# A change to a kernel

A Trainium2 kernel in raw Bass. Each change is traced through the code before it is run; then its result is given, and at the end why.

## The inputs

From the reference program:

~~~python
D_MODEL = 1024
BATCH = 1
SEQ = 256
DEPTH = 2
D_NSA = 512
D_LRU = 512
D_CONV = 512
D_MIX = D_NSA + D_LRU + D_CONV
HEAD_DIM = 64
N_HEADS = D_NSA // HEAD_DIM
N_KV = 2
N_REP = N_HEADS // N_KV
KV_W = N_KV * HEAD_DIM
L_CMP = 32
S_CMP = 16
CMP_HIDDEN = 256
L_SLC = 64
K_SEL = 16
WINDOW = 512
Q_BLOCK = 128
N_BRANCH = 3
ROPE_THETA = 10000.0
LRU_BLOCKS = 8
LRU_BLOCK_W = D_LRU // LRU_BLOCKS
LRU_CONV = 4
LRU_C = 8.0
CONV_K = 31
EPS = 1e-6
NEG = -1e30
FORCE = 1e4
COL_SIZES = (D_NSA, KV_W, KV_W, KV_W, KV_W, KV_W, KV_W, N_HEADS * N_BRANCH,
             D_NSA, D_LRU, D_LRU, D_CONV, D_CONV, D_CONV)
N_IN = D_NSA * 2 + KV_W * 6 + N_HEADS * N_BRANCH + D_LRU * 2 + D_CONV * 3
DEPTH_2 = 1
GRID_W = 64
CTX_LEN = 256
N_MOD = 6
MLA_HEADS = 4
MLA_Q_RANK = 256
MLA_KV_RANK = 128
MLA_NOPE = 128
MLA_ROPE = 64
MLA_V = 128
MLA_QK = MLA_NOPE + MLA_ROPE
ROPE_AXIS = MLA_ROPE // 2
ROPE_BASE = 10000.0
ML_HEADS = 4
ML_QK = 64
ML_V = 128
ML_CHUNK = 64
CONV_W = 3
PEER_HEADS = 8
def setup_inputs(seed=0):
    out = dict(first_inputs(seed))
    for name, value in second_inputs(seed + 1).items():
        if name != "x":
            out[name + "_2"] = value
    return out
def setup_inputs(seed=0):
    import zlib
    import numpy as np
    out = dict(_drawn_inputs(seed))
    spreads = {}
    factors = {'norm_g': 3.872,
     'b_gate': 8.0,
     'cmp_pos': 8.0,
     'lru_b_a': 8.0,
     'lru_b_i': 8.0,
     'conv_dw_b': 3.957,
     'conv_ln_g': 6.725,
     'conv_ln_b': 7.409,
     'final_g': 2.676,
     'b_ada_2': 5.685,
     'g_norm1_2': 8.0,
     'g_cq_2': 8.0,
     'g_ckv_2': 8.0,
     'g_qn_2': 8.0,
     'g_kn_2': 8.0,
     'b_igate_2': 64.0,
     'g_mlstm_2': 64.0,
     'g_norm2_2': 29.051}
    for name, (base, spread) in spreads.items():
        noise = np.random.default_rng([zlib.crc32(name.encode()), seed]).standard_normal(out[name].shape)
        drawn = base * np.exp(spread * noise) if base else spread * noise
        out[name] = __import__('jax').numpy.asarray(drawn.astype(out[name].dtype))
    for name, factor in factors.items():
        out[name] = (out[name] * factor).astype(out[name].dtype)
    return out
~~~

## The kernel

This version passes the check below. Parts that the changes do not touch are left out, as marked.

~~~python
from contextlib import ExitStack
import numpy as np
import concourse.bass as bass
from concourse import mybir
F32 = mybir.dt.float32
I32 = mybir.dt.int32
U32 = mybir.dt.uint32
ALU = mybir.AluOpType
ACT = mybir.ActivationFunctionType
AX = mybir.AxisListType
MUL, ADD, SUB, MAX, MIN = ALU.mult, ALU.add, ALU.subtract, ALU.max, ALU.min
P = 128
# ... lines 13 to 22 left out
FT = WIDE // P
NCMP, CMP_PAD, L_CMP, S_CMP, CMP_HID = 15, 16, 32, 16, 256
# ... lines 25 to 32 left out
ML_H, ML_QK, ML_V = 4, 64, 128
# ... lines 34 to 38 left out
TILES = 2 * NT
SIDE = 32
PEER_H, N_KEYS, TOPK = 8, 128, 16
SLOTS = PEER_H * TOPK
# ... lines 43 to 45 left out
def constants():
    p, f = np.arange(P)[:, None], np.arange(P)[None, :]
    t = np.arange(T).reshape(NT, P)
    n = np.arange(CMP_PAD)
    parts = {}
    parts["ident"] = np.eye(P)
    parts["zeros"] = np.zeros((P, P))
    parts["lower"] = np.where(f <= p, 0.0, NEG)
    parts["upper"] = np.where(f >= p, 0.0, NEG)
    ok = (n[None, None] < NCMP) & (n[None, None] * S_CMP + L_CMP - 1 <= t.T[:, :, None])
    parts["cmp_neg"] = np.where(ok, 0.0, NEG).reshape(P, -1)
    parts["cmp_one"] = ok.astype(float).reshape(P, -1)
    parts["blocks"] = (np.arange(P)[:, None] // CMP_PAD == np.arange(HEADS)[None]).astype(float)
    inv = (np.float32(10000.0) ** (-np.arange(0, HD, 2, dtype=np.float32) / np.float32(HD)))
    parts["inv_freq"] = np.broadcast_to(inv, (P, HD // 2))
    half = ROPE2 // 4
    inv2 = np.float32(10000.0) ** (-np.arange(half, dtype=np.float32) * np.float32(2.0 / (2 * half)))
    ang = np.stack([(t // 64).T, (t % 64).T], -1).astype(np.float32)[..., None] * inv2
    parts["cos2"] = np.cos(ang).reshape(P, -1)
    parts["sin2"] = np.sin(ang).reshape(P, -1)
    parts["fold"] = (np.arange(P)[:, None] % SIDE == np.arange(SIDE)[None]).astype(float)
    parts["iota"] = np.broadcast_to(np.arange(TOPK), (P, TOPK))
    parts["ones"] = np.ones((P, P))
    at, where = 0, {}
    for name, a in parts.items():
        where[name] = (at, at + a.shape[1])
        at += a.shape[1]
    return np.concatenate(list(parts.values()), 1).astype(np.float32), where
# ... lines 74 to 96 left out
class Events:
# ... lines 98 to 105 left out
    def tell(self, ins, name, *key, by=1):
        sem = self.sem(name)
        ins.then_inc(sem, by)
# ... lines 109 to 115 left out
    def at(self, name, *key):
        return self.sem(name), self.counted[(name, *key)] if self.counted else 1
class Runs:
    def __init__(self, events, engine, name):
        self.events, self.engine, self.name = events, engine, name
        self.newest, self.met = None, {}
    def wait_ge(self, sem, value):
        if self.met.get(sem.name, 0) < value:
            self.engine.wait_ge(sem, value)
            self.met[sem.name] = value
# ... lines 126 to 128 left out
    def mark(self, ins, tell=None):
        self.newest = self.events.tell(ins, *(tell or (self.name,)))
        return self.newest
class Tensor(Runs):
    def mm(self, out, lhsT, rhs, start=True, stop=True, tell=None, **kw):
        ins = self.engine.matmul(out, lhsT, rhs, start=start, stop=stop, **kw)
        if tell:
            self.mark(ins, tell)
    def turn(self, out, a, ident, tell=None):
        ins = self.engine.transpose(out, a, ident)
        if tell:
            self.mark(ins, tell)
class Vector(Runs):
    def tt(self, out, a, b, op, tell=None, settled=True):
# ... lines 143 to 145 left out
    def ts(self, out, a, s1, op0, s2=None, op1=None, tell=None, settled=True):
        if settled:
            self.settle()
        if s2 is None:
            return self.mark(self.engine.tensor_scalar(out, a, s1, None, op0), tell)
        return self.mark(self.engine.tensor_scalar(out, a, s1, s2, op0, op1), tell)
    def stt(self, out, a, s, b, op0, op1, tell=None, settled=True):
# ... lines 153 to 155 left out
    def copy(self, out, a, tell=None, settled=True):
# ... lines 157 to 159 left out
    def inverse(self, out, a, tell=None):
        self.settle()
        return self.mark(self.engine.reciprocal(out, a), tell)
    def total(self, out, a, op, tell=None):
        self.settle()
        return self.mark(self.engine.tensor_reduce(out, a, AX.X, op), tell)
    def fill(self, out, value, tell=None):
        return self.mark(self.engine.memset(out, value), tell)
    def scan(self, out, a, b, init, op0, op1, tell=None, settled=True):
# ... lines 169 to 171 left out
    def with_total(self, out, a, b, scale, init, op0, op1, total, tell=None):
        self.settle()
        return self.mark(self.engine.tensor_tensor_reduce(out, a, b, scale, init, op0, op1, total), tell)
class Scalar(Runs):
    def f(self, out, a, func, tell=None, settled=True, **kw):
        if settled:
            self.settle()
        return self.mark(self.engine.activation(out, a, func, **kw), tell)
    def copy(self, out, a, tell=None):
# ... lines 181 to 183 left out
    def tt(self, out, a, b, op, tell=None):
        self.settle()
        return self.mark(self.engine.tensor_tensor(out, a, b, op), tell)
    def copy(self, out, a, tell=None):
        self.settle()
        return self.mark(self.engine.tensor_copy(out, a), tell)
class Sync(Runs):
    def load(self, out, in_, *tell, **kw):
        self.events.tell(self.engine.dma_start(out, in_, **kw), *tell, by=16)
class Banks:
# ... lines 194 to 199 left out
    def take(self, *key):
# ... lines 201 to 205 left out
        self.events.table[("bank of", *key)] = bank
# ... lines 207 to 210 left out
    def where(self, key):
        return self.events.table[("bank of", *key)]
# ... lines 213 to 222 left out
        self.at = ev.at
# ... lines 224 to 241 left out
def condition_memory(nc, stack):
    def tile(name, shape, dt=F32):
        return stack.enter_context(nc.sbuf_tensor("cond_" + name, shape, dt))[:]
    return {name: tile(name, shape) for name, shape in (
        ("rows", [R_END, P]), ("vec", [P, R_END]), ("sT", [P, KT, SIDE]), ("mod", [P, 48, 2]), ("mod_rows", [P, 512]), ("scale1", [P, 2, KT]),
        ("block", [P, 3, NT, 3]))}
def first_memory(nc, stack, cond):
# ... lines 249 to 251 left out
    for name, shape in (
# ... lines 253 to 256 left out
            ("r1", [P, WIDE // 2]), ("r2", [P, WIDE // 2]), ("rows", [N_ROWS, WIDE]), ("w2", [P, 2, 2, HD]),
# ... lines 258 to 292 left out
def weight(m, l, name):
# ... lines 294 to 316 left out
    for half in range(2):
# ... lines 318 to 344 left out
    act.f(root, inverse, ACT.Sqrt, tell=("block_root", name, tt))
def block_normed(c, block, x, name, tt):
# ... lines 347 to 354 left out
    else:
        src, to = (block["ctx"], block["ctx"]) if name == "ctx" else (x, block["xn"])
        dve.ts(to[:, tt, :], src[:, tt, :], root, MUL, tell=("block_normed", name, tt))
def block_turned(c, block, K, name, tt):
    c.pe.wait_ge(*c.at("block_normed", name, tt))
    for half in range(2):
# ... lines 361 to 371 left out
def block_filled(c, block, name, tt):
    dve, cond = c.dve, c.cond
    to, a = (block["hT_ctx"], 1) if name == "ctx" else (block["hT"], 0)
    for half in range(2):
        dve.wait_ge(*c.full("blockT", name, tt, half))
        for k in range(4):
            kt = 4 * half + k
            dve.ts(to[:, kt, tt * P:tt * P + P], c.banks.tile("blockT", name, tt, half)[:, k * P:k * P + P],
# ... lines 380 to 392 left out
def first_tensor(c, m, block, K, l):
    pe, at, take, filled = c.pe, c.at, c.banks.take, c.banks.filled
    ident, hT, mixT, cond = K["ident"], m["hT"], m["mixT"], m["cond"]
    qT, kT, vr, S, PT, O = m["qT"], m["kT"], m["vr"], m["S"], m["PT"], c.held
    def by_feature(name, ch):
        view, landed = weight(m, l, name)
# ... lines 399 to 404 left out
    def by_token(name, tt, n=WIDE, l=l):
        view, landed = weight(m, l, name)
# ... lines 407 to 421 left out
    for ch in range(FT):
        pe.turn(bank[:, ch * N_ROWS:(ch + 1) * N_ROWS], m["rows"][:, ch * P:ch * P + P], ident[0:N_ROWS, 0:N_ROWS],
# ... lines 424 to 428 left out
    if l == 0:
        bank = take("cond_vec")
        pe.wait_ge(*at("cond_rows_in", "conv"))
        pe.turn(bank[:, 0:R_END], cond["rows"], ident[0:R_END, 0:R_END], tell=filled("cond_vec"))
# ... lines 433 to 469 left out
    def compress(b):
        view, landed = weight(m, l, f"cmp{b}")
# ... lines 472 to 481 left out
        for half in range(2):
# ... lines 483 to 495 left out
        for half in range(2):
# ... lines 497 to 512 left out
    def turned(u, qt):
        bank = take("turned", l, u)
        pe.wait_ge(*at("weights_of_head", l, u))
        for b in range(2):
            for kt in range(qt + 1):
                to = (b * (qt + 1) + kt) * P
                pe.turn(bank[:, to:to + P], S[:, 2 * (u % IN_FLIGHT) + b, kt * P:kt * P + P], ident,
# ... lines 520 to 524 left out
    def values(u, qt, i, g):
# ... lines 526 to 531 left out
        for b in range(2):
            for kt in range(qt + 1):
                of = (b * (qt + 1) + kt) * P
                pe.mm(O[1 + b][:, h * HD:h * HD + HD], PT[:, u % 3, of:of + P], vr[:, 1 + b, kt, g * HD:g * HD + HD],
# ... lines 536 to 555 left out
    def pointwise(ch):
        view, landed = weight(m, l, "pw2")
# ... lines 558 to 564 left out
    def mix_out(key, parts, tt, n):
        bank = take(key, l, tt, n)
        for i in parts:
            view, landed = weight(m, l, f"out{i}")
# ... lines 569 to 573 left out
    def modulation(j):
        view, landed = weight(m, l, "ada" + "ABCD"[j])
# ... lines 576 to 666 left out
def load_weights(c, m, A, l, name):
    sp = c.sp
    order = [(l0, w) for l0 in range(DEPTH) for w in LAYER_WEIGHTS]
# ... lines 670 to 676 left out
    view, landed = weight(m, l, name)
    sp.load(view.rearrange("p k n -> p (k n)"), src, *landed)
def load_condition(c, m, A):
    sp, rows = c.sp, m["cond"]["rows"]
    for r, name, k in ((R_C, "c_2", 8), (R_G1, "g_norm1_2", 8), (R_G2, "g_norm2_2", 8), (R_ADA, "b_ada_2", 48),
                       (R_GCQ, "g_cq_2", 2), (R_GKV, "g_ckv_2", 1), (R_GML, "g_mlstm_2", 4)):
        sp.load(rows[r:r + k, :], A[name].rearrange("o (k p) -> (o k) p", p=P), "cond_rows_in", name)
    sp.load(rows[R_CC:R_G1, :], A["c_ctx_2"].rearrange("(k p) -> k p", p=P), "cond_rows_in", "c_ctx")
    sp.load(rows[R_CONV:R_END, :], A["conv_qk_2"].rearrange("o k (c p) -> (o k c) p", p=P), "cond_rows_in", "conv")
def load_rows(c, m, A, l):
    sp, rows, one = c.sp, m["rows"], slice(l, l + 1)
# ... lines 688 to 690 left out
    sp.load(rows[ROW_DW:ROW_LC, :], A["conv_dw_w"][one].rearrange("o k c -> (o k) c"), "rows_in", l, "dw")
    sp.load(rows[ROW_LC:ROW_LCB, :], A["lru_conv_w"][one].rearrange("o k c -> (o k) c"), "rows_in", l, "lc")
    if l == 0:
        sp.load(rows[ROW_LAM:ROW_LAM + DEPTH, :], A["lru_lam"], "rows_in", l, "lam")
    for at_row, name in ((ROW_LCB, "lru_conv_b"), (ROW_BA, "lru_b_a"), (ROW_BI, "lru_b_i"),
                         (ROW_DWB, "conv_dw_b"), (ROW_LNG, "conv_ln_g")):
        sp.load(rows[at_row:at_row + 1, :], A[name][one, :], "rows_in", l, name)
    sp.load(rows[ROW_LNB:ROW_LNB + 1, :], A["conv_ln_b"][one, :], "rows_in", l)
def load_small(c, m, A, l):
    sp, at, one = c.sp, c.at, slice(l, l + 1)
# ... lines 701 to 717 left out
    sp, at = c.sp, c.at
# ... lines 719 to 763 left out
    dve.inverse(out, out, tell=tell)
def first_vector_start(c, m, K):
    dve, at = c.dve, c.at
# ... lines 767 to 769 left out
def positions_vector(c, m, K):
    dve, at = c.dve, c.at
# ... lines 772 to 776 left out
    part2 = float(np.float32(np.round((two_pi - part1) * 2**21) / 2**21))
# ... lines 778 to 798 left out
    for half in range(2):
# ... lines 800 to 809 left out
def first_vector(c, m, block, K, x, l):
    dve, at, emptied = c.dve, c.at, c.banks.emptied
# ... lines 812 to 815 left out
    def taps(out, src, row_w, row_b, first, end, tell=None):
        dve.settle()
        step = {}
        for j in range(first, end):
            for ch in range(FT):
                to = tell if (j, ch) == (end - 1, FT - 1) else None
                if ch in step:
                    dve.wait_ge(*step[ch])
                if j == 0:
                    step[ch] = dve.ts(out[:, ch, :], src[:, ch, 0:T], vec[:, ch, row_w:row_w + 1], MUL,
                                      vec[:, ch, row_b:row_b + 1], ADD, tell=to, settled=False)
                else:
                    step[ch] = dve.stt(out[:, ch, :], src[:, ch, j:j + T], vec[:, ch, row_w + j:row_w + j + 1],
                                       out[:, ch, :], MUL, ADD, tell=to, settled=False)
    def conv_taps(first, end):
        taps(conv, ubuf, ROW_DW, ROW_DWB, first, end, tell=("conv_done", l) if end == DW_TAPS else None)
# ... lines 832 to 847 left out
        dve.tt(v2, a, s4, MUL, tell=bank_tell)
# ... lines 849 to 900 left out
        dve.ts(sT, sT, 0.5, MUL, tell=("sT_ready", 0))
# ... lines 902 to 920 left out
    for b in range(2):
        for g in range(KV):
            ap = pair[:, b, g, :]
            src = bass.AP(ap.tensor, ap.offset, [ap.ap[0], [2, 8], [S_CMP, NCMP]])
            src2 = bass.AP(ap.tensor, ap.offset + 16, [ap.ap[0], [2, 8], [S_CMP, NCMP]])
# ... lines 926 to 930 left out
    taps(xc, lbuf, ROW_LC, ROW_LCB, 0, LRU_TAPS, tell=("xc_ready", l))
    S, mx, PT, sums, coef = m["S"], m["mx"], m["PT"], m["sums"], m["coef"]
# ... lines 933 to 942 left out
    def compressed_scores(u, qt):
        of = slice(qt * CMP_PAD, qt * CMP_PAD + CMP_PAD)
        for g in range(KV):
            dve.wait_ge(*full("c_scores", l, u, g))
            dve.stt(pc[:, g * REP:g * REP + REP, :],
                    tile("c_scores", l, u, g)[:, 0:REP * CMP_PAD].rearrange("p (h n) -> p h n", h=REP), HD ** -0.5,
                    wide(K["cmp_neg"][:, of].unsqueeze(1), [P, REP, CMP_PAD]), MUL, ADD,
# ... lines 950 to 954 left out
        dve.tt(pc, pc, wide(K["cmp_one"][:, of].unsqueeze(1), [P, HEADS, CMP_PAD]), MUL, tell=("c_weights", l, u))
# ... lines 956 to 1023 left out
        dve.inverse(inv, inv, tell=("conv_inverse", l))
# ... lines 1025 to 1033 left out
        dve.stt(act, act, 1.0, conv, ADD, MUL, tell=("conv_act_ready", l))
# ... lines 1035 to 1081 left out
        elif step in TAPS_AT and step != 3:
# ... lines 1083 to 1125 left out
    act, at, emptied = c.act, c.at, c.banks.emptied
# ... lines 1127 to 1130 left out
    half, neg = (m["sc"][:, i * 2 * FT:(i + 1) * 2 * FT].rearrange("p (c l) -> p c l", l=DEPTH)[:, :, l] for i in range(2))
# ... lines 1132 to 1171 left out
    S, mx, sums, PT, pc, zn = m["S"], m["mx"], m["sums"], m["PT"], m["pc"], m["zn"]
# ... lines 1173 to 1199 left out
        act.f(fd, fd, ACT.Sqrt, tell=("lru_root", l))
# ... lines 1201 to 1248 left out
                act.f(pc, pc, ACT.Exp, tell=("c_exp", l, step))
        between(step)
        if 1 <= step <= len(UNITS):
            kind, qt, i, g = UNITS[step - 1]
            turned(step - 1, 2 * (qt + 1) * P if kind == "head" else P)
        if step == 7:
            act.wait_ge(*at("conv_normed", l))
            act.f(m["conv_act"], conv, ACT.Tanh, scale=0.5, tell=("conv_tanh", l))
        if l + 1 < DEPTH and step == X_NORMED_AT:
            squares(l + 1, 0)
            root(l + 1, 0)
        if l + 1 == DEPTH:
            for work in BLOCK_NORMS.get(step, ()):
                block_squares(c, block, x, *work)
    if l + 1 < DEPTH:
        squares(l + 1, 1)
        root(l + 1, 1)
MIX_WEIGHTS = {
    "mla": ("w0", 0, KT, B_QK + 16), "qk": ("w1", 0, KT, B_V - B_QK), "v": ("wo", 0, KT, 512),
    "uq": ("w0", 0, 2, MLA_H * QK), "ukv": ("w0", 2 * MLA_H * QK, 1, MLA_H * (NOPE + MLA_V)), "o": ("w1", 0, KT, 512),
    "ada4": ("wo", 0, KT, 512), "ada5": ("w1", 0, KT, 512), "ada10": ("w0", 0, KT, 512), "ada11": ("wo", 0, KT, 512),
    "out0": ("wo", 0, 4, D), "out1": ("w1", 0, 4, D), "out1 again": ("wo", 0, 4, D)}
HEAD_WORK = ([("uq", 0, 0)] + [("ukv", i, i - NT if i >= NT else None) for i in range(TILES)] + [("uq", 1, 1)])
HEAD_FILL = [[("v", 2)], [("v", 3)], [("o", 0)], [("o", 1)], [("ada", 4)], [("ada", 5), ("gate", 4)],
             [("ada", 11), ("gate", 5)]]
TILE_FILL = {0: [("ada", 10), ("gate", 11)], 1: [("gate", 10)]}
SOURCES = [[(0, 1, 2), (0, 1, 2, 3)], [(0, 1, 2, 3), (0, 1, 3)]]
ROWS2 = SIDE + ML_H
def mix_weight(m, name):
    buffer, col, k, n = MIX_WEIGHTS[name]
    view = m[buffer][:, col:col + k * n].rearrange("p (k n) -> p k n", k=k)
    return view, ("mix_ukv_in" if name == "ukv" else f"mix_{buffer}_in", name)
def second_memory(nc, stack):
    def tile(name, shape, dt=F32):
        return stack.enter_context(nc.sbuf_tensor("e_" + name, shape, dt))[:]
    m = {}
    for name, shape, dt in (
            ("h2q", [P, 2, D], F32), ("hT", [P, 2 * KT * T], F32), ("gt2", [P, D], F32), ("w_pq", [P, KT, 2 * P], F32),
# ... lines 1287 to 1293 stand in the diff
    return m
def mix_memory(nc, stack, second, cond):
    def tile(name, shape, dt=F32):
        return stack.enter_context(nc.sbuf_tensor("m_" + name, shape, dt))[:]
    m = dict(cond, gt2=second["gt2"])
    first, later = {}, {}
    for name, shape in (("ctx", [P, NT, D]), ("xn", [P, NT, D]), ("w0", [P, 4096]), ("w1", [P, 4096])):
        m[name] = tile(name, shape)
    for name, shape in (("W", [P, 2, 2, TILES, P]), ("mixT", [P, KT, P]), ("o_gate", [P, ML_H * ML_V]),
                        ("qnT", [P, MLA_H, P])):
        first[name] = tile(name + "0", shape)
    for name, shape in (
            ("knT", [P, MLA_H, 2 * T]), ("krT", [P, 2, 2 * T]), ("qrT", [P, 2, T]), ("qnT", [P, MLA_H, P]),
            ("vm", [P, TILES, MLA_H, MLA_V]), ("lkT", [P, 2, 2 * T]), ("lqT", [P, 2, T]), ("M", [ROWS2, 2 * T])):
        (later if name == "qnT" else m)[name] = tile(name, shape)
    for name, shape in (("W", [P, 1, 2, TILES, P]), ("mixT", [P, KT, P]), ("o_gate", [P, ML_H * ML_V]),
                        ("hn", [P, ML_H, 2, ML_V + 1]), ("masked", [P, 1, 2, P])):
        later[name] = tile(name + "1", shape)
    for name, shape in (
            ("wo", [P, 4096]), ("gt1", [P, D]), ("v_ext", [P, TILES, ML_H, ML_V + 1]), ("qk_lat", [P, 4, T + 2]),
            ("k_ctx", [P, 2, T + 2]),
            ("b_if", [P, 16]), ("convw", [P, 4, 3]), ("g_ml", [P, ML_H]),
            ("small", [P, 64]), ("scale2", [P, KT]), ("gates", [P, TILES, 16]),
            ("gcol", [P, 2, TILES, ML_H]), ("ecol", [P, NT, ML_H, 2]),
            ("att_den", [P, NT, MLA_H]), ("den", [P, ML_H, 2])):
        m[name] = tile(name, shape)
    m["hT"], m["hT_ctx"] = (second["hT"][:, i * KT * T:(i + 1) * KT * T].rearrange("p (k t) -> p k t", k=KT) for i in range(2))
    m["fin_g"], m["sq"] = second["h2q"][:, 0], second["h2q"][:, 1]
    flat = second["w_pq"].rearrange("p k n -> p (k n)")
    m["cq"] = flat[:, 0:NT * Q_RANK].rearrange("p (t n) -> p t n", t=NT)
    a = NT * Q_RANK
    b = a + TILES * (KV_RANK + ROPE2)
    m["ckv"] = flat[:, a:b].rearrange("p (t n) -> p t n", t=TILES)
    heads = [flat[:, b:b + MLA_H * QK], m["ctx"][:, 0, 0:MLA_H * QK]]
    m["both"] = [ap.rearrange("p (h d) -> p h d", h=MLA_H) for ap in heads]
    m["cqT"] = m["ctx"][:, 1, 0:2 * T].rearrange("p (k t) -> p k t", k=2)
    m["ckvT"] = m["ctx"][:, 1, 2 * T:4 * T]
    m["sq4"] = m["sq"][:, 0:MLA_H * QK].rearrange("p (h d) -> p h d", h=MLA_H)
# ... lines 1332 to 1336 left out
    rows = m["xn"].rearrange("p t d -> p (t d)")
    m["gate_i"], m["gate_f"], m["F"], m["E"] = (rows[0:ROWS2, i * 2 * T:(i + 1) * 2 * T] for i in range(4))
    m["raw"], m["sig"] = (m["fin_g"][:, i * 2 * T:(i + 1) * 2 * T].rearrange("p (b t) -> p b t", b=2) for i in range(2))
    m["G"] = m["fin_g"][0:ROWS2, 0:2 * T]
    first["hn"] = rows[:, 0:ML_H * 2 * (ML_V + 1)].rearrange("p (h d v) -> p h d v", h=ML_H, d=2)
    first["masked"] = rows[:, 1200:1200 + 4 * P].rearrange("p (b d t) -> p b d t", b=2, d=2)
# ... lines 1343 to 1354 left out
def mix_tensor(c, m, K):
    pe, at, take, filled = c.pe, c.at, c.banks.take, c.banks.filled
# ... lines 1357 to 1416 left out
        for half in range(2):
# ... lines 1418 to 1424 left out
        for half in range(2):
# ... lines 1426 to 1440 left out
    def columns():
# ... lines 1442 to 1445 left out
        for i in range(NT):
            of = (TILES + i) * ROWS2
            pe.turn(bank[:, of:of + ROWS2], m["E"][:, T + i * P:T + i * P + P], ident[0:ROWS2, 0:ROWS2],
# ... lines 1449 to 1531 left out
        half = slice((h % 2) * ML_QK, (h % 2) * ML_QK + ML_QK)
# ... lines 1533 to 1570 left out
        for half in range(2):
# ... lines 1572 to 1582 left out
    sp, at = c.sp, c.at
# ... lines 1584 to 1595 left out
def mix_vector(c, m, K, x):
    dve, at, emptied = c.dve, c.at, c.banks.emptied
# ... lines 1598 to 1605 left out
    def ranks(o):
# ... lines 1607 to 1611 left out
    def convolve(ch):
        src = qk_lat[:, ch, :] if ch < 4 else k_ctx[:, ch - 4, :]
        wc = ch if ch < 4 else ch - 2
        to = raw[:, ch % 2, :]
        dve.ts(to, src[:, 0:T], m["convw"][:, wc, 0:1], MUL)
        dve.stt(to, src[:, 1:T + 1], m["convw"][:, wc, 1:2], to, MUL, ADD)
        dve.stt(to, src[:, 2:T + 2], m["convw"][:, wc, 2:3], to, MUL, ADD, tell=("raw_ready", ch))
    def silu(ch):
        dve.wait_ge(*at("raw_tanh", ch))
        to = T if ch < 4 else 0
        out = lqT[:, ch, :] if ch < 2 else lkT[:, ch - 2 if ch < 4 else ch - 4, to:to + T]
# ... lines 1623 to 1630 left out
    ranks(0)
    ranks(1)
    block_normed(c, m, x, "lat", NT - 1)
    ranks(2)
# ... lines 1635 to 1639 left out
    ranks(3)
# ... lines 1641 to 1657 left out
    for name, src, n_tiles, width, of in (("cq", cq, NT, Q_RANK, 0), ("ckv", ckv, TILES, KV_RANK, 12)):
        sums, root, inv = (small[:, of + i * 4:of + i * 4 + n_tiles] for i in range(3))
# ... lines 1660 to 1670 left out
    for d in range(2):
        of = slice(d * SIDE, d * SIDE + ML_H)
        dve.copy(both[0][:, :, of], gates[:, :, d * ML_H:(d + 1) * ML_H])
        dve.tt(both[1][:, :, of], f[:, :, d * ML_H:(d + 1) * ML_H], tmp[:, 2, :, d * ML_H:(d + 1) * ML_H], SUB,
# ... lines 1675 to 1694 left out
    def sums(d):
# ... lines 1696 to 1700 left out
        def end(ap, part):
            to = part * T + (T - 1 if d == 0 else 0)
            return ap[side, to:to + 1]
# ... lines 1704 to 1710 left out
    dve.tt(E, F, M, ADD, tell=("E_sum", 0))
# ... lines 1712 to 1731 left out
        dve.tt(b, b, r1, ADD, tell=("heads_normed", n))
# ... lines 1733 to 1773 left out
class TileOnVector:
# ... lines 1775 to 1793 left out
    def masked(self, h):
        c, tt, to = self.c, self.tt, self.s["masked"]
        c.dve.wait_ge(*c.full("levels", tt, h))
        if h >= to.shape[1]:
            c.dve.wait_ge(*c.taken("levels", tt, h - to.shape[1]))
        c.dve.stt(to[:, h % to.shape[1]], c.banks.tile("levels", tt, h)[:, 0:2 * P].rearrange("p (d t) -> p d t", d=2), -1.0,
                  self.K["masks"][:, ::-1], MUL, ADD, tell=("levels_masked", tt, h))
    def scored(self, h):
        c, tt, W = self.c, self.tt, self.s["W"]
        W = W[:, h % W.shape[1]]
# ... lines 1804 to 1846 left out
    def filled(self, to, half):
        c, m, tt = self.c, self.m, self.tt
        c.dve.wait_ge(*c.full("h2T", tt, half))
        for k in range(4):
            kt = 4 * half + k
            c.dve.ts(to[:, kt, tt * P:tt * P + P], c.banks.tile("h2T", tt, half)[:, k * P:k * P + P], m["scale2"][:, kt:kt + 1], MUL,
# ... lines 1853 to 1857 left out
def mix_scalar(c, m, K, x):
    act, at, emptied = c.act, c.at, c.banks.emptied
# ... lines 1860 to 1864 left out
    for name, src, n_tiles, width, of in (("cq", cq, NT, Q_RANK, 0), ("ckv", ckv, TILES, KV_RANK, 12)):
        sums, root, inv = (small[:, of + i * 4:of + i * 4 + n_tiles] for i in range(3))
# ... lines 1867 to 1871 left out
        act.f(inv, root, ACT.Sqrt, tell=("m_root", name))
# ... lines 1873 to 1884 left out
    def product(n):
# ... lines 1886 to 1889 left out
        for half in range(2):
            to = slice(2 * half, 2 * half + 2)
            act.wait_ge(*full(kind, i, half))
            bank = tile(kind, i, half)
            if kind == "uq":
                act.copy(heads[:, to, :], bank[:, 0:2 * QK].rearrange("p (h d) -> p h d", h=2), tell=emptied("uq", i, half))
            else:
                b4 = bank[:, :].rearrange("p (h e d) -> p h e d", h=2, e=2)
                act.copy(heads[:, to, 0:NOPE], b4[:, :, 0, :])
                act.copy(m["vm"][:, i, to, :], b4[:, :, 1, :], tell=emptied("ukv", i, half))
# ... lines 1900 to 1956 left out
class TileOnScalar:
# ... lines 1958 to 1978 left out
    def decays(self, h):
# ... lines 1980 to 1986 left out
        for d, src in work:
            bias, to = m["gcol"][:, d, src, h:h + 1], W[:, h % W.shape[1], d, src, :]
            if src == NT + tt:
                c.act.f(to, masked[:, h % masked.shape[1], d, :], ACT.Exp, bias=bias)
            else:
                c.act.f(to, c.banks.tile("levels", tt, h)[:, d * P:d * P + P], ACT.Exp, bias=bias, scale=-1.0,
# ... lines 1993 to 2002 left out
    def lstm_turned(self, half):
        c, tt = self.c, self.tt
        c.act.wait_ge(*c.full("lstmT", tt, half))
        for e in range(2):
            h = 2 * half + e
            c.act.f(self.s["mixT"][:, 4 + h, :], c.banks.tile("lstmT", tt, half)[:, e * P:e * P + P], ACT.Copy,
                    scale=self.m["g_ml"][:, h:h + 1], tell=c.banks.emptied("lstmT", tt, half) if e else None)
    def squares(self):
        c, tt = self.c, self.tt
        c.act.wait_ge(*c.at("x_mixed", tt))
        c.act.f(self.s["sq"], self.x[:, tt, :], ACT.Square, accum_out=self.m["small"][:, 56 + tt:57 + tt], tell=("m_squares", "h2", tt))
    def root(self):
        c, tt, small = self.c, self.tt, self.m["small"]
        c.act.wait_ge(*c.at("m_inverse", "h2", tt))
        c.act.f(small[:, 60 + tt:61 + tt], small[:, 58 + tt:59 + tt], ACT.Sqrt, tell=("m_root", "h2", tt))
    def filled(self, to, half):
        c, m, tt = self.c, self.m, self.tt
        c.act.wait_ge(*c.full("h2T", tt, half))
        for k in range(4):
            kt = 4 * half + k
            c.act.f(to[:, kt, tt * P:tt * P + P], c.banks.tile("h2T", tt, half)[:, k * P:k * P + P], ACT.Identity,
                    scale=m["scale2"][:, kt:kt + 1], bias=m["mod"][:, 24 + kt, 0:1],
                    tell=c.banks.emptied("h2T", tt, half) if k == 3 else None)
BUFS, BATCH = TOPK, 4
QUARTERS = P // SIDE
LEAD = 5
TURNS = [(h, 0) for h in range(LEAD)] + [(LEAD - 1, 1)] + [(h, t) for h in range(LEAD, PEER_H) for t in range(NT)]
TURNS += [(h, 1) for h in range(LEAD - 1)]
PER_TURN = BUFS // BATCH
BATCHES = len(TURNS) * PER_TURN
ROOM_AT = {2: 8, 3: 17}
def places_of_batches():
    place, before, latest = [], [], {0: None, 1: None}
    for g in range(BATCHES):
        latest.update({p: None for p, first in ROOM_AT.items() if first == g})
        p = min(latest, key=lambda p: (-1 if latest[p] is None else latest[p], p))
        place.append(p)
        before.append(latest[p])
# ... lines 2041 to 2046 stand in the diff
    size = 2 if g < ROOM_AT[3] else BATCH
    return [(c, c + size) for c in range(0, BATCH, size)]
def last_part(g):
    return g, parts_of_batch(g)[-1][0]
ROUTING_STEPS = ("queries", "copied", "scores", "scored", "halves", "candidates", "places", "list", "weights", "weighted")
ROUTING_AT = {1: (None, None, None, None, 0, 1, 2, 4, 6, 7), 2: (4, 6, 6, 7, 7, 8, 9, 10, 12, 13),
              FIRST_OF[1]: (28, 30, 30, 31, 31, 32, 33, 34, 36, 37)}
for turn in range(3, len(TURNS)):
    ROUTING_AT.setdefault(turn, tuple(8 * turn - 14 + i for i in (0, 2, 2, 3, 4, 5, 6, 8, 10, 11)))
def routing_at(half):
    return [(step, k) for k, halves in ROUTING_AT.items() for step, at_half in zip(ROUTING_STEPS, halves) if at_half == half]
def second_tile_at(g):
    work = [("values", g - 1)] if 1 <= g <= MLA_H else []
    work += [("attention", g)] if g < MLA_H else []
    work += [("outputs", g - 4)] if 4 <= g < 4 + ML_H else []
    work += [("levels", g - 3)] if 3 <= g < 3 + ML_H else []
    return work + {5: [("att_out",)], 6: [("att_turn",)], 7: [("out0", 0)], 8: [("out0", 1), ("summed", 0)],
                   9: [("gated", 0), ("summed", 1)], 10: [("turn", 0), ("gated", 1)], 11: [("turn", 1), ("out1", 0)],
                   12: [("out1", 1), ("mixed",)], 13: [("normed",)], 14: [("filled",)], 15: [("quarter", 0)],
                   16: [("quarter", 1)], 17: [("quarter", 2)], 18: [("quarter", 3)]}.get(g, [])
def peer_memory(nc, stack, second, cond):
    def tile(name, shape, dt=F32):
        return stack.enter_context(nc.sbuf_tensor("e_" + name, shape, dt))[:]
    m = dict(second)
    m["uv"] = [tile(f"uv{j}", [P, 2 * D]) for j in range(BUFS)]
    more = tile("h2q1", [P, QUARTERS, D])
    left = second["hT"][:, KT * T:].rearrange("p (c d) -> p c d", c=2)
    m["h2q"] = [[left[:, 0], left[:, 1], second["h2q"][:, 0], second["h2q"][:, 1]], [more[:, c] for c in range(QUARTERS)]]
    m["hT"] = second["hT"][:, 0:KT * T].rearrange("p (k t) -> p k t", k=KT)
    m["scores"] = cond["mod_rows"][:, 0:2 * N_KEYS].rearrange("p (a k) -> p a k", a=2)
    m["fold_w"] = cond["mod_rows"][:, 2 * N_KEYS:].rearrange("p (b n s) -> p b n s", b=2, n=BATCH)
    return m
def peer_tensor(c, m, mix, K):
    pe, at, take, filled = c.pe, c.at, c.banks.take, c.banks.filled
    bank_k, bank_q = c.banks.tiles[0:2]
    acc = [c.banks.tiles[4:6], c.banks.tiles[6:8]]
    hT, ident = m["hT"], K["ident"]
# ... lines 2084 to 2087 left out
    def queries(k):
        tt = TURNS[k][1]
# ... lines 2090 to 2093 left out
        for a in range(2):
            for kt in range(KT):
                if k in (FIRST_OF[0], FIRST_OF[1]) and kt % 4 == 0:
                    pe.wait_ge(*c.taken("h2T", tt, kt // 4))
                pe.mm(bank_q[:, a * P:a * P + P], m["w_pq"][:, kt, a * P:a * P + P], hT[:, kt, tt * P:tt * P + P],
# ... lines 2099 to 2105 left out
    def spread(bank, src, tell):
# ... lines 2107 to 2112 left out
    def list_spread(k):
        pe.wait_ge(*at("chosen_set", k))
        leave_keys()
        spread(bank_k[:, 2 * P + BUFS:2 * P + 2 * BUFS], m["e01"][:, 0], ("list_spread", k))
        in_keys[:] = [("list_set", k)]
    def weights_spread(k):
        pe.wait_ge(*at("routed", k))
        leave_keys()
        spread(bank_k[:, 2 * P:2 * P + BUFS], m["best"][:, k % 2], ("weight_spread", k))
# ... lines 2122 to 2124 left out
        for half in range(2):
# ... lines 2126 to 2131 left out
    def add(g, c0, c1):
        k, batch = divmod(g, PER_TURN)
        tt = TURNS[k][1]
        first, last = (k, batch) == (FIRST_OF[tt], 0), (k, batch) == (LAST_OF[tt], PER_TURN - 1)
# ... lines 2136 to 2140 left out
        if g == BATCHES - 1:
            work.sort(key=lambda w: w[1])
        for h, n in work:
            j = PLACE[g] * BATCH + n
            if g == BATCHES - 1:
                pe.wait_ge(*at(f"v_in{j}", g))
            tell = (f"uv_free{PLACE[g]}{n // 2}", g) if h and n % 2 else None
            if last and (h, n) == (0, BATCH - 1):
                tell = ("sum_done", tt)
            pe.mm(acc[tt][h][n * SIDE:n * SIDE + SIDE, :], m["diag"][:, j, :], m["uv"][j][:, D + h * 512:D + h * 512 + 512],
# ... lines 2151 to 2204 left out
    for g in range(BATCHES):
# ... lines 2206 to 2216 left out
def key_turn(k):
    return k - 1 if k and TURNS[k][0] == TURNS[k - 1][0] else k
LOADED = [k for k in range(len(TURNS)) if key_turn(k) == k]
def keys_held(k):
    return ("keys", "keysT")[LOADED.index(key_turn(k)) % 2]
def load_head(c, m, A, k):
    sp, at = c.sp, c.at
    head, n = TURNS[k][0], LOADED.index(k)
    if n >= 2:
        sp.wait_ge(*at("scores_done", LOADED[n - 1] - 1))
    sp.load(m[keys_held(k)].rearrange("p a n -> p (a n)"), A["keys"][head], f"{keys_held(k)}_in", k)
    if k:
        sp.wait_ge(*at("queries_done", k - 1))
    sp.load(m["w_pq"].rearrange("p k n -> p (k n)"), A["w_pq"][head], "w_pq_in", k)
def peer_sync(c, m, mix, A, x, out):
    sp, at = c.sp, c.at
    sp.wait_ge(*c.full("rope", len(HEAD_WORK) - 1))
    for k in range(len(TURNS)):
# ... lines 2235 to 2245 left out
def peer_vector(c, m, mix, K, x):
    dve, at = c.dve, c.at
    h2q, bank_k = m["h2q"], c.banks.tiles[0]
    acc = [c.banks.tiles[4:6], c.banks.tiles[6:8]]
    sv, si, sif, cand, hot, best, pos, part, partf, e01, gap, norm, rest = (
        m[n] for n in ("sv", "si", "sif", "cand", "hot", "best", "pos", "part", "partf", "e01", "gap", "norm", "rest"))
# ... lines 2252 to 2254 left out
        dve.settle()
        dve.mark(c.nc.vector.max_index(out_i[:, 0:8], out_v[:, 0:8], values))
        dve.settle()
        dve.mark(c.nc.vector.match_replace(scratch, out_v[:, 0:8], values, -3e38))
        dve.settle()
        dve.mark(c.nc.vector.max(out_v[:, 8:16], scratch))
        dve.settle()
        return dve.mark(c.nc.vector.max_index(out_i[:, 8:16], out_v[:, 8:16], scratch))
    shape = [P, TOPK, TOPK]
    def halves(k):
        dve.wait_ge(*at("scores_set", k))
        for a in range(2):
            top16(m["scores"][:, a, :], rest[:, 0:N_KEYS], sv[:, a, :], si[:, a, :])
        dve.settle()
        dve.copy(sif, si, tell=("halves_done", k))
    def candidates(k):
        top = best[:, k % 2]
        if k >= 2:
            dve.wait_ge(*at("weight_spread", k - 2))
        dve.tt(cand.rearrange("p (i j) -> p i j", i=TOPK), wide(sv[:, 0, :].unsqueeze(2), shape),
               wide(sv[:, 1, :].unsqueeze(1), shape), ADD)
        top16(cand, rest, top, pos)
        dve.tt(gap, top, wide(top[:, 0:1], [P, TOPK]), SUB, tell=("gap_set", k))
    def places(k):
        top, total = best[:, k % 2], norm[:, k % 2:k % 2 + 1]
        for a, (op, by) in enumerate(((ALU.logical_shift_right, 4), (ALU.bitwise_and, 15))):
            dve.ts(part, pos, by, op)
            dve.copy(partf, part)
            dve.tt(hot, wide(partf.unsqueeze(2), shape), wide(K["iota"].unsqueeze(1), shape), ALU.is_equal)
            dve.tt(hot, hot, wide(sif[:, a, :].unsqueeze(1), shape), MUL)
            dve.total(e01[:, a], hot, ADD)
        dve.stt(e01[:, 0], e01[:, 0], float(N_KEYS), e01[:, 1], MUL, ADD, tell=("chosen_set", k))
        dve.wait_ge(*at("exp_set", k))
        dve.inverse(total, total)
        dve.ts(top, top, total, MUL, tell=("routed", k))
    def listed(k):
        dve.wait_ge(*at("list_spread", k))
        spread = bank_k[:, 2 * P + BUFS:2 * P + 2 * BUFS]
# ... lines 2293 to 2298 stand in the diff
            if step not in names:
                continue
            if step == "halves":
                halves(k)
            elif step == "candidates":
                candidates(k)
            elif step == "places":
                places(k)
            elif step == "list":
                listed(k)
    def dots(g, c0, c1):
        tt = TURNS[g // PER_TURN][1]
        for n in range(c0, c1):
            j = PLACE[g] * BATCH + n
            dve.wait_ge(*at(f"uv_in{j}", g))
            if n == c0 and BEFORE[g] is not None:
                dve.wait_ge(*at("gelu_set", *last_part(BEFORE[g])))
            if g // PER_TURN == FIRST_OF[tt] and n == c0:
                dve.wait_ge(*c.taken("h2q", tt, QUARTERS - 1, 1))
            u = m["uv"][j][:, 0:D]
            dve.mark(c.nc.vector.tensor_tensor_reduce(u, u, h2q[tt][n], 1.0, 0.0, MUL, ADD, m["dot"][:, j:j + 1]),
                     ("dots_set", g, c0) if n == c1 - 1 else None)
    def finish(tt):
        g = LAST_OF[tt] * PER_TURN + PER_TURN - 1
        for h in range(2):
            cols = slice(h * 512, h * 512 + 512)
            dve.wait_ge(*(at(f"uv_free{PLACE[g]}1", g) if h else at("sum_done", tt)))
            dve.tt(h2q[tt][0][:, cols], acc[tt][h], m["gt2"][:, cols], MUL, tell=("x_scaled", tt, h))
            if (tt, h) != (NT - 1, 0):
                dve.tt(x[:, tt, cols], x[:, tt, cols], h2q[tt][0][:, cols], ADD, tell=("x_final", tt, h))
    first, later = TileOnVector(c, mix, K, x, 0), TileOnVector(c, mix, K, x, 1)
    def mixers(step, *a):
        if step == "attention":
            later.att_max(*a)
        elif step == "att_out":
            later.attention_out()
        elif step == "summed":
            later.lstm_summed(*a)
# ... lines 2337 to 2355 left out
    listed(0)
    for g in range(BATCHES):
# ... lines 2358 to 2373 left out
        if g == (LAST_OF[0] + 1) * PER_TURN:
            finish(0)
    finish(1)
def peer_scalar(c, m, mix, K, x):
    act, at = c.act, c.at
# ... lines 2379 to 2392 left out
    def weighted(k):
        act.wait_ge(*at("weight_spread", k))
        act.copy(m["weight"][:, k % 2], bank_k[:, 2 * P:2 * P + BUFS], tell=("weight_set", k))
    def gelu(g, c0, c1):
        cols = slice(PLACE[g] * BATCH + c0, PLACE[g] * BATCH + c1)
        act.wait_ge(*at("dots_set", g, c0))
        act.f(m["act"][:, cols], m["dot"][:, cols], ACT.Gelu, tell=("gelu_set", g, c0))
        if BEFORE[g] is not None:
            for half in range(c0 // 2, (c1 + 1) // 2):
                act.wait_ge(*at(f"uv_free{PLACE[g]}{half}", BEFORE[g]))
        for n in range(c0, c1):
            j = PLACE[g] * BATCH + n
            act.f(m["diag"][:, j, :], m["fold_w"][:, g % 2, n, :], ACT.Copy, scale=m["act"][:, j:j + 1], settled=n == c0,
                  tell=("diags_set", g, c0) if n == c1 - 1 else None)
    def folded(g):
        k, batch = divmod(g, PER_TURN)
        for n in range(BATCH):
            slot = batch * BATCH + n
            act.f(m["fold_w"][:, g % 2, n, :], K["fold"], ACT.Copy, scale=m["weight"][:, k % 2, slot:slot + 1], settled=n == 0)
    def quarter_set(tt, q):
        for half in range(2):
# ... lines 2414 to 2442 left out
        elif step == "normed":
            later.root()
        elif step == "filled":
            later.filled(m["hT"], 0)
            later.filled(m["hT"], 1)
    def mixers_late(step, *a):
        if step == "attention":
            later.att_turned(*a)
        elif step == "mixed":
            later.squares()
        elif step == "quarter":
            quarter_set(1, *a)
    first.filled(m["hT"], 0)
    queries(0)
    scores(0)
    for q in range(QUARTERS):
        quarter_set(0, q)
    soft(0)
    weighted(0)
    queries(1)
    scores(1)
    act.wait_ge(*at("spare_set", 0))
    folded(0)
    for g in range(BATCHES):
        one, *others = parts_of_batch(g)
        gelu(g, *one)
        for step in sorted(second_tile_at(g), key=lambda step: step[0] != "levels"):
            mixers(*step)
        route(routing_at(2 * g), "copied", "scored", "candidates", "weighted")
        if second_tile_at(g) or any(step == "candidates" for step, _ in routing_at(2 * g)):
            act.f(m["spare"], m["spare"], ACT.Gelu)
        for more in others:
            gelu(g, *more)
        for step in second_tile_at(g):
            mixers_late(*step)
        route(routing_at(2 * g + 1), "copied", "scored", "candidates", "weighted")
        if g + 1 < BATCHES:
            folded(g + 1)
# ... lines 2481 to 2488 stand in the diff
            pool.wait_ge(*at("list_set", g // PER_TURN))
        for n in range(BATCH):
            if BEFORE[g] is None and PLACE[g] == 2 and n == 0:
                pool.wait_ge(*at("att_values", 1, MLA_H - 1))
            if BEFORE[g] is None and PLACE[g] == 2 and n == BATCH - 1:
                pool.wait_ge(*c.full("lstm_scores", 1, ML_H - 1))
            if BEFORE[g] is None and PLACE[g] == 3 and n == 0:
                pool.wait_ge(*c.taken("h2T", 1, 1))
# ... lines 2497 to 2503 stand in the diff
    for n in range(BATCH):
        j = PLACE[BATCHES - 1] * BATCH + n
        fetch(m["uv"][j][:, D:2 * D], halves, m["listed_uv"][:, 1, n:n + 1], f"v_in{j}", BATCHES - 1)
    cols = slice(0, 512)
    pool.wait_ge(*at("x_scaled", NT - 1, 0))
    pool.tt(x[:, NT - 1, cols], x[:, NT - 1, cols], m["h2q"][NT - 1][0][:, cols], ADD, tell=("x_final_by_pool", NT - 1, 0))
def program(nc, A, out, counted):
    with ExitStack() as keep:
        return parts_of(nc, keep, A, out, counted)
def parts_of(nc, keep, A, out, counted):
    c = Core(nc, counted)
    _, where = constants()
    x = nc.alloc_sbuf_tensor("x_sb", [P, NT, D], F32)[:]
    table = nc.alloc_sbuf_tensor("constants", [P, max(b for _, b in where.values())], F32)[:]
    K = {name: table[:, a:b] for name, (a, b) in where.items()}
    zeros = where["zeros"][0]
    K["masks"] = table[:, zeros + P:zeros + 3 * P].rearrange("p (d t) -> p d t", d=2)
    K["mask2"] = table[:, zeros:zeros + 2 * P]
    cond = c.cond = condition_memory(nc, keep)
    with ExitStack() as stack:
        first = first_memory(nc, stack, cond)
    with ExitStack() as stack:
        second = second_memory(nc, stack)
        with ExitStack() as inner:
            mix = mix_memory(nc, inner, second, cond)
        with ExitStack() as inner:
            peer = peer_memory(nc, inner, second, cond)
    rows = A["x"].rearrange("b (t p) d -> p (b t) d", p=P)
    c.sp.load(x[:, 0, :], rows[:, 0, :], "x0_in", 0)
    c.sp.load(table[:, 0:P], A["constants"][:, 0:P], "identity_in", 0)
    c.sp.load(first["grows"], A["norm_g"][0:1, :].rearrange("o (k p) -> (o k) p", p=P), "gain_in", 0)
    load_weights(c, first, A, 0, "q")
    c.sp.load(x[:, 1, :], rows[:, 1, :], "x1_in", 0)
    c.sp.load(first["posi"], A["positions"].rearrange("b (t p) -> p (b t)", p=P), "pos_in", 0,
              allow_slow_non_contiguous=True)
    c.sp.load(table[:, P:], A["constants"][:, P:], "constants_in", 0)
    c.pe.wait_ge(*c.at("identity_in", 0))
    c.banks.rotate(0, 1, 2, 3, 7)
    for l in range(DEPTH):
        first_tensor(c, first, mix, K, l)
    first_vector_start(c, first, K)
# ... lines 2545 to 2561 left out
_USED = ["x", "positions", "norm_g", "b_gate", "cmp_pos", "cmp_w2", "lru_conv_w",
         "lru_conv_b", "lru_w_a", "lru_b_a", "lru_w_i", "lru_b_i", "lru_lam", "conv_dw_w",
         "conv_dw_b", "conv_ln_g", "conv_ln_b", "final_g", "c_2", "ctx_2",
         "c_ctx_2", "b_ada_2", "g_norm1_2", "g_cq_2", "g_ckv_2",
         "g_qn_2", "g_kn_2", "conv_qk_2", "b_igate_2", "b_fgate_2", "g_mlstm_2",
         "w_out_2", "g_norm2_2"]
def declared(nc, arrays):
    A = {}
    for name, a in arrays.items():
        A[name] = nc.dram_tensor(f"in_{name}_dram", a.shape, mybir.dt.from_np(a.dtype), kind="ExternalInput").ap()
    return A, nc.dram_tensor("out_0_dram", (T, D), F32, kind="ExternalOutput").ap()
def rows_laid(w):
    k = w.shape[0] // P
    return w.reshape(k, P, -1).transpose(1, 0, 2).reshape(P, -1)
def weights_laid(inputs):
    laid = []
    for l in range(DEPTH):
        for name, _, _, _, n in LAYER_WEIGHTS:
            if name in COLUMN:
                w = inputs["w_in"][l][:, COLUMN[name]:COLUMN[name] + n]
            elif name.startswith("cmp"):
                w = inputs["cmp_w1"][l, int(name[3:])]
            elif name == "pw2":
                w = inputs["conv_w_pw2"][l]
            elif name.startswith("out"):
                w = inputs["w_out"][l][int(name[3:]) * 512:int(name[3:]) * 512 + 512]
            else:
                continue
            laid.append((f"layer{l}_{name}", rows_laid(w)))
    laid += [(f"ada{a}", rows_laid(inputs["w_ada_2"][0][:, a * 512:a * 512 + 512])) for a in range(12)]
    w_in = inputs["w_in_2"][0]
    laid += [("mix_mla", rows_laid(np.concatenate([w_in[:, 0:B_QK], w_in[:, B_G:B_G + 16]], axis=1)))]
    laid += [(f"mix_{name}", rows_laid(w_in[:, a:b])) for name, a, b in (("qk", B_QK, B_V), ("v", B_V, B_O), ("o", B_O, B_G))]
    laid += [(f"mix_{name}", rows_laid(inputs[f"w_{name}_2"][0])) for name in ("uq", "ukv")]
    return laid + [(f"mix_out{i}", rows_laid(inputs["w_out_2"][0][i * 512:i * 512 + 512])) for i in range(2)]
def kernel(**inputs):
    import concourse.bacc as bacc
    from concourse.bass_utils import run_bass_kernel_spmd
# ... lines 2600 to 2606 stand in the diff
    nc = bacc.Bacc("TRN2", target_bir_lowering=False, num_devices=1)
    program(nc, *declared(nc, arrays), counted)
    r = run_bass_kernel_spmd(nc, [{f"in_{name}_dram": a for name, a in arrays.items()}], core_ids=[0])
    return r.results[0]["out_0_dram"].reshape(1, T, D)
~~~

## The check

Each version is built for the chip and then run in the instruction-level simulator with its race detector on. The run must end, and the outputs must be finite and agree with the reference within bounds. A version can fail by a data race, a semaphore race, a deadlock, NaN or inf, wrong values, a read of memory that it has not written, or a refusal by the build. The simulator fills memory that was never written with NaN and refuses most reads of bytes that still belong to an earlier tile.

## Change 1, to the kernel above

~~~diff
--- before.py
+++ after.py
@@ -1287,7 +1287,7 @@
             ("keys", [P, 2, P], F32), ("keysT", [P, 2, P], F32), ("qT", [P, 2, P], F32), ("cand", [P, TOPK * TOPK], F32),
             ("rest", [P, TOPK * TOPK], F32), ("hot", [P, TOPK, TOPK], F32), ("diag", [P, BUFS, SIDE], F32),
             ("dot", [P, BUFS], F32), ("act", [P, BUFS], F32), ("spare", [P, 1], F32),
-            ("listed", [P, 2, BUFS], U32), ("listed_uv", [P, 2, BATCH], U32), ("weight", [P, 2, BUFS], F32), ("sv", [P, 2, TOPK], F32), ("si", [P, 2, TOPK], U32),
+            ("listed", [P, 2, BUFS], U32), ("listed_uv", [P, 2, BATCH], U32), ("listed_back", [P, 2, BUFS], U32), ("weight", [P, 2, BUFS], F32), ("sv", [P, 2, TOPK], F32), ("si", [P, 2, TOPK], U32),
             ("sif", [P, 2, TOPK], F32), ("best", [P, 2, TOPK], F32), ("pos", [P, TOPK], U32), ("part", [P, TOPK], U32),
             ("partf", [P, TOPK], F32), ("e01", [P, 2, TOPK], F32), ("gap", [P, TOPK], F32), ("norm", [P, 2], F32)):
         m[name] = tile(name, shape, dt)
@@ -2041,6 +2041,8 @@
         latest[p] = g
     return place, before
 PLACE, BEFORE = places_of_batches()
+IN_HALVES = range(10, len(TURNS))
+HALF_ROWS = N_KEYS * N_KEYS // 2
 LAST_OF = {tile: max(k for k, t in enumerate(TURNS) if t[1] == tile) for tile in range(NT)}
 FIRST_OF = {tile: min(k for k, t in enumerate(TURNS) if t[1] == tile) for tile in range(NT)}
 def parts_of_batch(g):
@@ -2293,6 +2295,8 @@
         if k == len(TURNS) - 1:
             for half in range(2):
                 dve.ts(m["listed_uv"][:, half], spread[:, BUFS - BATCH:BUFS], 2.0, MUL, float(half), ADD)
+        if k in IN_HALVES:
+            dve.ts(m["listed_back"][:, k % 2], spread, -1.0, MUL, float(N_KEYS * N_KEYS - 1), ADD)
         dve.copy(m["listed"][:, k % 2], spread, tell=("list_set", k))
     def route(steps, *names):
         for step, k in steps:
@@ -2481,8 +2485,8 @@
 def peer_gpsimd(c, m, A, x):
     pool, at = c.pool, c.at
     halves = A["experts"].rearrange("n (a d) -> (n a) d", a=2)
-    def fetch(to, rows, of, *tell):
-        ins = c.nc.gpsimd.indirect_dma_start(out=to, out_offset=None, in_=rows, in_offset=bass.IndirectOffsetOnAxis(ap=of, axis=0))
+    def fetch(to, rows, of, *tell, **kw):
+        ins = c.nc.gpsimd.indirect_dma_start(out=to, out_offset=None, in_=rows, in_offset=bass.IndirectOffsetOnAxis(ap=of, axis=0), **kw)
         c.events.tell(ins, *tell, by=16)
     for g in range(BATCHES):
         if g % PER_TURN == 0:
@@ -2497,7 +2501,11 @@
             if BEFORE[g] is not None:
                 pool.wait_ge(*at(f"uv_free{PLACE[g]}{n // 2}", BEFORE[g]))
             j, slot = PLACE[g] * BATCH + n, g % PER_TURN * BATCH + n
-            if g < BATCHES - 1:
+            if g < BATCHES - 1 and g // PER_TURN in IN_HALVES:
+                ranks = [m[name][:, g // PER_TURN % 2, slot:slot + 1] for name in ("listed", "listed_back")]
+                fetch(m["uv"][j], A["experts"], ranks[0], f"uv_in{j}", "half", g, bounds_check=HALF_ROWS - 1, oob_is_err=False)
+                fetch(m["uv"][j], A["experts_back"], ranks[1], f"uv_in{j}", g, bounds_check=HALF_ROWS - 1, oob_is_err=False)
+            elif g < BATCHES - 1:
                 fetch(m["uv"][j], A["experts"], m["listed"][:, g // PER_TURN % 2, slot:slot + 1], f"uv_in{j}", g)
             else:
                 fetch(m["uv"][j][:, 0:D], halves, m["listed_uv"][:, 0, n:n + 1], f"uv_in{j}", g)
@@ -2600,7 +2608,7 @@
     rows = np.concatenate([inputs["expert_u_2"][0], inputs["expert_v_2"][0]], axis=1)
     w_pq = inputs["w_pq_2"][0].reshape(KT, P, PEER_H, 2 * P).transpose(2, 1, 0, 3).reshape(PEER_H, P, KT * 2 * P)
     keys = inputs["sub_keys_2"][0].transpose(0, 3, 1, 2).reshape(PEER_H, P, 2 * N_KEYS)
-    laid = [("constants", constants()[0]), ("experts", rows), *weights_laid(inputs), ("w_pq", w_pq), ("keys", keys)]
+    laid = [("constants", constants()[0]), ("experts", rows), ("experts_back", rows[::-1]), *weights_laid(inputs), ("w_pq", w_pq), ("keys", keys)]
     arrays = {name: np.ascontiguousarray(a) for name, a in laid + [(n, inputs[n]) for n in _USED]}
     draft = bacc.Bacc("TRN2", target_bir_lowering=False, num_devices=1)
     counted = program(draft, *declared(draft, arrays), {})
~~~

### Trace

1. Diff inventory.
- Hunk 1 adds the SBUF tile `listed_back`, [P, 2, 16] U32, 128 bytes per partition.
- Hunk 2 adds `IN_HALVES = range(10, len(TURNS))` and `HALF_ROWS = 8192`.
- Hunk 3 adds a Vector `ts` in `listed(k)`, reading the PSUM slice `spread` and writing `listed_back[:, k % 2]`, ahead of the `list_set` copy.
- Hunk 4 lets `fetch` pass keywords to the indirect DMA.
- Hunk 5 replaces one gather into `uv[j]` by two gathers into the same `uv[j]`, both on semaphore `uv_in{j}`, with keys `("half", g)` and `(g)`.
- Hunk 6 adds the DRAM input `experts_back`, which is `rows[::-1]`.

2. Which turns are affected? `TURNS` has 5 + 1 + 6 + 4 = 16 entries, so `IN_HALVES` is 10..15. `PER_TURN` is 16 // 4 = 4 and `BATCHES` is 64. The two-gather branch covers g = 40..62. Batch 63 fails `g < BATCHES - 1` and keeps the separate u and v fetches. `listed(15)` still writes `listed_uv`, so batch 63 is unaffected.

3. Are the indices right? An expert number e lies in 0..16383. Forward index e passes the bound 8191 when e <= 8191. The backward index is -e + 16383, which passes when e >= 8192. For e = 0 the pair is 0 and 16383, and only the first is in bounds. For e = 8191 it is 8191 and 8192, first only. For e = 8192 it is 8192 and 8191, second only. For e = 16383 it is 16383 and 0, second only. Row 16383 - e of `rows[::-1]` is row e of `rows`. Every value is an integer below 2^24, so the fp32 arithmetic is exact and the result is never negative before it becomes U32. Each partition therefore gets exactly one intended row if out-of-range rows are skipped, which is what `oob_is_err=False` requests. The values close as correct.

4. Is `listed_back` written before it is read? For k = 10 the "list" step is at half 8*10 - 14 + 8 = 74, within batch 37. Pool reads it first at g = 40, after the `list_set` wait for turn 10. The increment sits on `dve.copy(m["listed"]...)`, which follows the new `ts`. The body of `Vector.copy` is left out; its signature has `settled=True`, and the printed wrappers with that default settle on the preceding marked instruction. `ts` marks itself. On that reading `list_set` implies that `listed_back` is complete.

5. Can `listed_back[:, 0]` be overwritten while a gather still reads it? Turn 12 writes slot 0 at half 90, batch 45. Turn 10 used slot 0 for g = 40..43. By batch 45 Vector's earlier `dots` calls have waited on `at(f"uv_in{j}", g)` for those batches. That count includes both gathers. The first writer, turn 10, has no earlier reader in slot 0. The last, turn 15, uses slot 1 after turn 13's four batches. No overwrite race is shown here.

6. Is the new Vector operand legal? It has one PSUM input, immediates, and a U32 output in SBUF. The adjacent `listed_uv` instruction has the same form, and the PSUM page of the Trainium skill permits Vector reads at element alignment. The PE's next use of the keys bank is tied to `list_set`, per `in_keys[:] = [("list_set", k)]`; `leave_keys` itself is left out. The copy that carries `list_set` comes after the new read, so the read falls under the same protection.

7. Can the shared semaphore be met by the wrong increments? Each gather adds 16. The key `(g)` is recorded after the second, so its threshold is the previous total plus 32. Only both complete gathers can reach it. The next gather into the same j is issued after Pool waits for `uv_free`, and that follows consumption. The DMA page of the Trainium skill warns about a threshold that a later transfer can help fill; here no third transfer on that semaphore is in flight. A partial count such as 16 mixes both gathers, but nothing waits for the `"half"` key. The semaphore question closes without a fault.

8. What orders the two gathers against each other? Take g = 40, n = 0. Pool waits once for `uv_free` when `BEFORE[g]` is not None, then issues:
`fetch(m["uv"][j], A["experts"], ranks[0], f"uv_in{j}", "half", g, ...)`
`fetch(m["uv"][j], A["experts_back"], ranks[1], f"uv_in{j}", g, ...)`.
No `pool.wait_ge` on `at(f"uv_in{j}", "half", g)` stands between them. Both name the same destination, the full [128, 2048] fp32 tile, 8192 bytes in each of 128 partitions. The DMA page of the Trainium skill says that two DMAs on one queue or engine are not ordered in completion and that a completion wait is the available ordering. Pool's program order therefore does not order these writes.

9. Does the disjointness of step 3 remove the conflict? On live data the partitions with e <= 8191 belong to the first gather and the others to the second, so no byte gets two real writes. That fact lives only in the index contents. The destination access patterns of the instructions overlap completely. A detector that compares access patterns sees two unordered writes of 128 whole partitions; one that follows only rows actually moved sees none. The Trainium skill does not say which the detector does. The middle trip g = 51 and the last, g = 62, have the same pair with no wait. By contrast, batch 63 gathers into `[:, 0:D]` and `[:, D:2 * D]` on two semaphores, disjoint by pattern.

10. Could stale or unwritten bytes reach an output? A skipped row leaves the old contents of `uv[j]`, and the complementary gather supplies that row. The Vector wait needs both, so `dots` does not read a half-filled tile. Step 3's partition of indices also rules out NaN from a missing row.

11. Space and build. The tile grows by 128 bytes per partition, while the total cannot be formed because memory lines are left out. `experts_back` is in `laid`, becomes contiguous through `np.ascontiguousarray`, and is declared by the loop over `arrays`. The `**kw` arguments reach only `indirect_dma_start`; the `"half"` element stays in `tell`. No refusal appears.

12. Weighing. Indices, semaphore totals, tile reuse and values hold. The exposed place is the pair of gathers with identical destination patterns and no completion wait between them, first met at g = 40. The forecast is that the race detector reports unordered write against write on `uv[j]`. The alternative is a pass, should the detector count only rows inside the bounds.

Verdict before the run: it fails with a data race (chance of passing: 38 in 100).

### Result

The version failed with a data race.

~~~text
RaceCondition: Single-core race (core 0)
WRITE(e_uv4) without proper synchronization with prior op WRITE(e_uv4) that updates uv_in4 to 208, but this WRITE only waited on uv_in4 >= 192. Both are SDMA packets (numbered per (queue, engine) ring, over the whole run, in the order their producers registered them): prior is packets on SWDGE queue 0 (qPoolDynamic) engines 0,1,2,3,4,5,6,7,8,9,10,11,12,13,14,15 (#160 on engine 0); current is packets on SWDGE queue 0 (qPoolDynamic) engines 0,1,2,3,4,5,6,7,8,9,10,11,12,13,14,15 (#161 on engine 0): same ring (engine 0), but no packet from #160 up to (not including) #161 carries DMB or WB, and a b [cut]
Prior Instruction I-11083 :  PL DMACopy out=[dt.float32@e_uv4_set:[[2048, 128], [1, 2048]]] in=[dt.float32@in_experts_dram_set:[[2048, 16384], [1, 2048]], dt.uint32@e_listed_set:[[32, 128], [1, 1]], R[Pool_val_8191_11081]] queue=qPoolDynamic mode=Copy oob_is_err=False cce_op=AluOpType.bypass single_packet=False ant_dge_precooked=False  update:S[uv_in4]+=16
Current Instruction I-11086 :  PL DMACopy out=[dt.float32@e_uv4_set:[[2048, 128], [1, 2048]]] in=[dt.float32@in_experts_back_dram_set:[[2048, 16384], [1, 2048]], dt.uint32@e_listed_back_set:[[32, 128], [1, 1]], R[Pool_val_8191_11084]] queue=qPoolDynamic mode=Copy oob_is_err=False cce_op=AluOpType.bypass single_packet=False ant_dge_precooked=False  update:S[uv_in4]+=16
~~~

## Trying a fix

Step 8 found it: g = 40 has place 1, so j = 4. Twelve earlier fetches make `uv_in4` 192; the `"half"` gather raises it to 208, and the `experts_back` gather must wait for that. The same wait serves every j and g through 62.

~~~diff
--- before.py
+++ after.py
@@ -2505,4 +2505,5 @@
                 ranks = [m[name][:, g // PER_TURN % 2, slot:slot + 1] for name in ("listed", "listed_back")]
                 fetch(m["uv"][j], A["experts"], ranks[0], f"uv_in{j}", "half", g, bounds_check=HALF_ROWS - 1, oob_is_err=False)
+                pool.wait_ge(*at(f"uv_in{j}", "half", g))
                 fetch(m["uv"][j], A["experts_back"], ranks[1], f"uv_in{j}", g, bounds_check=HALF_ROWS - 1, oob_is_err=False)
             elif g < BATCHES - 1:
~~~

Pool holds the second gather until all 16 increments of the first have landed, so the two writes of `uv[j]` are ordered. Vector still waits for the second total, 224 at g = 40. The awaited gather depends on nothing later, so no deadlock is expected, and no space is added. The remaining risk is a hidden fault in how rows outside the bound are skipped, or in another pair of accesses that the first race hid. Chance of passing: 88 in 100.

The patched version passed the check.

The run confirms that the added wait removes the reported race and that no second fault shows in the simulator; the patched version was not run on a chip. The wait is real order and removes the unordered pair that the detector reports, with both gathers of the change kept. If rows outside the bound write nothing, the two gathers share no live byte, so the wait then orders more than the data needs and is there for the check. It gives up their overlap and holds back Pool's later fetches.

## Why change 1 failed

The deciding rule is in the message and on the DMA page of the Trainium skill: even on one ring, a later write is not ordered after an earlier write, and only the full semaphore count shows that the first has landed. Before the change, one gather filled each tile up to batch 62, and batch 63 wrote disjoint column halves.

On a chip the indices e and 16383 - e select complementary partitions, so no byte gets two live writes. If out-of-bounds rows write nothing, which the patched version also needs, only the checker objects. Harm on a chip was not run.

The trace in hindsight. Step 8 decided it, and its first batch, 40, agrees with the message.

Step 9 left open whether the detector looks at destination patterns or at rows moved; the message settles this, since it reports the full pattern although the live rows are disjoint. Step 4 rested on the left-out body of `Vector.copy` and step 6 on the left-out `leave_keys`. Steps 3 and 10 assumed that out-of-bounds rows are skipped without a write. The pass of the patched version supports that assumption in the simulator only.

To carry over. When two DMAs have destination patterns that overlap, even on one queue, look for a wait on the first one's full semaphore count before the second is issued. One gather split into two bounds-checked gathers into the same tile is such a pair. Complementary index contents do not satisfy a detector that compares destination patterns.
